# A change to a kernel

A Trainium2 kernel in raw Bass. Each change is traced through the code before it is run; then its result is given, and at the end why.

## The inputs

From the reference program:

~~~python
D_MODEL = 1024
BATCH = 1
SEQ = 1024
DEPTH = 1
DEC_BATCH = 1
DEC_SEQ = 64
PAST_LEN = 2048
CHUNK = 64
HEAD_DIM = 64
N_HEADS_A = 8
N_IDX_HEADS = 8
IDX_DIM = 64
TOPK_MAX = 256
N_HEADS_B = 8
N_KV_B = 2
GROUP_B = N_HEADS_B // N_KV_B
WINDOW = 128
WINDOW_CHUNKS = WINDOW // CHUNK
NUM_BUCKETS = 32
MAX_DISTANCE = 1024
D_FF = 4 * D_MODEL
EPS = 1e-6
Q_BLOCK = 128
NEG_INF = -1e30
WIDTH_A = N_HEADS_A * HEAD_DIM
WIDTH_B = N_HEADS_B * HEAD_DIM
SPLITS = (WIDTH_A, HEAD_DIM, HEAD_DIM, N_IDX_HEADS * IDX_DIM, IDX_DIM, N_IDX_HEADS,
          WIDTH_B, N_KV_B * HEAD_DIM, N_KV_B * HEAD_DIM, D_MODEL, D_MODEL)
IN_COLS = sum(SPLITS)
kernel_name = 'hybrid_stream_dsa_swa_step'
_drawn_inputs = setup_inputs
def setup_inputs(seed: int = 0) -> dict:
    key = jax.random.key(seed)
    ks = jax.random.split(key, 24)
    f32 = jnp.float32
    def nrm(k, shape, s):
        return jax.random.normal(k, shape, f32) * s
    w_c = min(WINDOW, PAST_LEN)
    return {
        'x_prompt': nrm(ks[0], (BATCH, SEQ, D_MODEL), 1.0),
        'x_sample': nrm(ks[1], (DEC_BATCH, DEC_SEQ, D_MODEL), 1.0),
        'cache_k_a': nrm(ks[2], (DEPTH, DEC_BATCH, PAST_LEN, HEAD_DIM), 1.0),
        'cache_v_a': nrm(ks[3], (DEPTH, DEC_BATCH, PAST_LEN, HEAD_DIM), 1.0),
        'cache_kidx': nrm(ks[4], (DEPTH, DEC_BATCH, PAST_LEN, IDX_DIM), 1.0),
        'cache_k_win': nrm(ks[5], (DEPTH, DEC_BATCH, w_c, N_KV_B, HEAD_DIM), 1.0),
        'cache_v_win': nrm(ks[6], (DEPTH, DEC_BATCH, w_c, N_KV_B, HEAD_DIM), 1.0),
        'c_prompt': nrm(ks[7], (BATCH, D_MODEL), 1.0),
        'c_sample': nrm(ks[8], (DEC_BATCH, D_MODEL), 1.0),
        'w_ada': nrm(ks[9], (DEPTH, D_MODEL, 6 * D_MODEL), 0.5 * D_MODEL ** -0.5),
        'b_ada': nrm(ks[10], (DEPTH, 6 * D_MODEL), 0.02),
        'g_norm1': 1.0 + nrm(ks[11], (DEPTH, D_MODEL), 0.05),
        'w_in': nrm(ks[12], (DEPTH, D_MODEL, IN_COLS), D_MODEL ** -0.5),
        'w_oa': nrm(ks[13], (DEPTH, WIDTH_A, D_MODEL), WIDTH_A ** -0.5),
        'w_ob': nrm(ks[14], (DEPTH, WIDTH_B, D_MODEL), WIDTH_B ** -0.5),
        'w_out': nrm(ks[15], (DEPTH, D_MODEL, D_MODEL), D_MODEL ** -0.5),
        'sinks': nrm(ks[16], (DEPTH, N_HEADS_B), 1.0),
        'rel_table': nrm(ks[17], (NUM_BUCKETS, N_HEADS_A + N_HEADS_B), 0.5),
        'g_norm2': 1.0 + nrm(ks[18], (DEPTH, D_MODEL), 0.05),
        'w_up': nrm(ks[19], (DEPTH, D_MODEL, D_FF), D_MODEL ** -0.5),
        'w_down': nrm(ks[20], (DEPTH, D_FF, D_MODEL), D_FF ** -0.5),
        'g_final': 1.0 + nrm(ks[21], (D_MODEL,), 0.05),
    }
def setup_inputs(seed=0):
    import zlib
    import numpy as np
    out = dict(_drawn_inputs(seed))
    spreads = {}
    factors = {'cache_k_a': 3.769,
     'cache_v_a': 3.176,
     'cache_kidx': 3.468,
     'sinks': 22.651,
     'rel_table': 4.677}
    for name, (base, spread) in spreads.items():
        noise = np.random.default_rng([zlib.crc32(name.encode()), seed]).standard_normal(out[name].shape)
        drawn = base * np.exp(spread * noise) if base else spread * noise
        out[name] = jnp.asarray(drawn.astype(out[name].dtype))
    for name, factor in factors.items():
        out[name] = (out[name] * factor).astype(out[name].dtype)
    return out
~~~

## The kernel

This version passes the check below. Parts that the changes do not touch are left out, as marked.

~~~python
from contextlib import ExitStack, contextmanager
import concourse.bass as bass
from concourse import mybir
F32 = mybir.dt.float32
F32R = mybir.dt.float32r
I32 = mybir.dt.int32
ALU = mybir.AluOpType
ACT = mybir.ActivationFunctionType
AX = mybir.AxisListType.X
P = 128
DM = 1024
SEQ = 1024
DEC = 64
PAST = 2048
CHUNK = 64
HD = 64
# ... lines 17 to 21 left out
NEG = -1e30
NEG_R = -float(2 ** 99 + 2 ** 98 + 2 ** 97)
IN_COLS = 4040
TOK = SEQ + DEC
KT = DM // P
NT = 9
NBLK = SEQ // P
SKEYS = PAST + DEC
GROUPS = [(0, 364), (364, 362), (726, 362)]
ACTW = KT * TOK
# ... lines 32 to 36 left out
T_QA, T_KV, T_QI, T_KI, T_QB, T_KB, T_VB, T_GATE, NTILE = 0, 4, 5, 9, 10, 14, 15, 16, 32
SEL_BLOCKS = list(range(2, NBLK))
SEL_OFF = {}
_o = 0
for _b in SEL_BLOCKS:
    SEL_OFF[_b] = _o
    _o += P * (_b + 1)
SEL_SAMPLE = _o
SEL_W = _o + SKEYS
NSEL = len(SEL_BLOCKS) + 1
Q0 = SEL_BLOCKS[0] * P
QTOK = TOK - Q0
# ... lines 49 to 63 left out
class Count:
    def __init__(self, n=0):
        self.n = n
    def next(self, k=1):
        self.n = self.n + k
        return self.n
# ... lines 70 to 78 left out
def attention_units():
    units = []
    for br in "ab":
        for pair in range(4):
            heads = [2 * pair, 2 * pair + 1]
# ... lines 84 to 92 left out
    piece = group = 0
    weighs = [0, 0]
    for n, u in enumerate(units + [None] * 4):
        if u:
# ... lines 97 to 103 left out
            for k0 in range(0, len(tiles), 4):
                u["groups"].append((group, weighs[group % 2], tiles[k0:k0 + 4]))
                weighs[group % 2] += 1
# ... lines 107 to 112 stand in the diff
def hybrid_step(nc, x_prompt, x_sample, cache_k_a, cache_v_a, cache_kidx, cache_k_win, cache_v_win,
                c_prompt, c_sample, w_ada, b_ada, g_norm1, w_in, w_oa, w_ob, w_out, sinks, rel_table,
                g_norm2, w_up, w_down, g_final, ident_in, swap_in, onehot_in,
                y_prompt, y_sample, k_a_p, v_a_p, kidx_p, k_win_p, v_win_p,
                k_a_s, v_a_s, kidx_s, k_win_s, v_win_s):
    with ExitStack() as ctx:
        ARENA, ARENA_AT = 53200, 16512
        ctx.enter_context(nc.sbuf_tensor("arena", [P, ARENA], F32))
        def at(name, shape, dt, off):
            size = 1
            for s in shape[1:]:
                size *= s
            assert off + size <= ARENA, name
            return nc.alloc_sbuf_tensor_at(name, shape, dt, offset=ARENA_AT + 4 * off)
        A, B, C = 0, 2 * ACTW, 4 * ACTW
# ... lines 128 to 133 left out
        def keep(name, shape, dt=F32):
            size = 1
            for s in shape[1:]:
                size *= s
            t = at(name, shape, dt, small[0])
            small[0] += -(-size // 8) * 8
            return t
# ... lines 141 to 148 stand in the diff
        gain1 = keep("gain1", [P, KT, 2])
        gain2 = keep("gain2", [P, KT, 2])
        vecT = keep("vecT", [P, 80])
# ... lines 152 to 157 stand in the diff
        key_bits = keep("key_bits", [P, NSEL], I32)
        bit = keep("bit", [P, 1], I32)
        cand = keep("cand", [P, NSEL], I32)
# ... lines 161 to 173 left out
        den = keep("den", [P, 4, 2])
        rden = keep("rden", [P, 4, 2])
        sink_b = keep("sink_b", [P, 8])
# ... lines 177 to 182 stand in the diff
        x_sq = at("x_sq", [P, DM], F32, B + 13312)
# ... lines 184 to 196 left out
        kidx_tok = at("kidx_tok", [P, NT, HD], F32, B + 8512)
        qI_hl = [at(f"qI_hl{s}", [P, 2 * QTOK], F32R, B + 9088 + 2 * QTOK * s) for s in range(2)]
# ... lines 199 to 205 stand in the diff
        half_sum = at("half_sum", [P, SKEYS], F32, B + 6336)
        count_dump = at("count_dump", [P, SEL_W], F32, B)
# ... lines 208 to 213 left out
        biasA = [at(f"biasA{s}", [P, SEQ], F32, B + 5504 + 1024 * s) for s in range(2)]
# ... lines 215 to 218 left out
        logit = [at(f"logit{s}", [P, 1024], F32, B + 10944 + 1024 * s) for s in range(3)]
# ... lines 220 to 225 stand in the diff
        y_lo = [at(f"y{b}_lo", [P, 4, TOK], F32R, A + ACTW * n + 4352) for n, b in enumerate("AB")]
        kAS_hi = at("kAS_hi", [P, PAST], F32R, A + ACTW)
        kAS_lo = at("kAS_lo", [P, PAST], F32R, A + ACTW + 2048)
        biasS = at("biasS", [P, SKEYS], F32, A + ACTW + 4096)
# ... lines 230 to 236 stand in the diff
        kBS_lo = at("kBS_lo", [P, 2, P], F32R, C + 4608)
        biasB = at("biasB", [P, 8, 2 * P], F32, C + SEL_W)
# ... lines 239 to 266 left out
        psum = ctx.enter_context(nc.psum_tensor("psum", [P, 8, 512], F32))
        psum_w = psum[:, :, :].rearrange("p b c -> p (b c)")
        def bank(b, n=512, rows=slice(0, P)):
            return psum_w[rows, 512 * b:512 * b + n]
# ... lines 271 to 274 left out
        def sem(name):
            if name not in names:
                names[name] = ctx.enter_context(nc.semaphore(name))
            return names[name]
        block = ctx.enter_context(nc.Block())
        units = attention_units()
# ... lines 281 to 283 left out
        NA = starts[4]
# ... lines 285 to 287 left out
        def turned_after(n):
            return [(p - 1, n - starts[p] - 1) for p in range(1, 8) if 1 <= n - starts[p] <= 3]
# ... lines 290 to 295 left out
        def lane_at(u, lane):
            return (512 if u["br"] == "a" else 256) * lane
        def piece_at(u, piece):
            return 1024 * (piece % 2) if u["br"] == "a" else 512 * ((piece - through(NA)) % 4)
        def reuses(u, piece):
# ... lines 301 to 306 stand in the diff
        def blocks(ap, n):
            return ap.rearrange("p (b c) -> p b c", c=min(n, P))
        def pair_slot(pair):
            return 0 if pair % 2 == 0 else (1 if pair < 4 else 2)
        def q_slot(hh):
# ... lines 312 to 317 stand in the diff
            pieces += [(NSEL - 1, pr, SEL_SAMPLE, c0, min(1024, SKEYS - c0)) for c0 in range(0, SKEYS, 1024)]
            pieces += [(n, 2 * pr + 1, SEL_OFF[b], 0, P * (b + 1)) for n, b in enumerate(SEL_BLOCKS)]
        NPIECE = len(pieces)
# ... lines 321 to 333 left out
        def q_groups(n):
            grp = pieces[n][0]
            last = TOK if grp == NSEL - 1 else P * (SEL_BLOCKS[grp] + 1)
# ... lines 337 to 344 left out
        def ada_out_at(j):
            return bank(6 + (NA + j) % 2, 512, slice(0, 2))[:, 2 * P:3 * P]
# ... lines 347 to 353 stand in the diff
        def sel_cols(n):
            if n < NSEL - 1:
                return slice(SEL_OFF[SEL_BLOCKS[n]], SEL_OFF[SEL_BLOCKS[n]] + P * (SEL_BLOCKS[n] + 1)), slice(0, P)
            return slice(SEL_SAMPLE, SEL_SAMPLE + SKEYS), slice(0, DEC)
        @block.sync
        def _(sp):
            jobs = Count()
            raw_in = sem("raw_in0"), sem("raw_in1")
            def twice(dst, make_src, signal):
                for half in range(2):
                    sp.dma_start(dst(slice(64 * half, 64 * half + 64)), make_src(half)).then_inc(signal, 16)
            sp.dma_start(ident[:, :], ident_in).then_inc(sem("ident_in"), 16)
            sp.dma_start(swap[:, :], swap_in).then_inc(sem("swap_in"), 16)
# ... lines 367 to 393 left out
                sp.wait_ge(sem("w_split"), jobs.next())
# ... lines 395 to 400 left out
            def load_in(t0, u, i=0):
                col = (t0 + u) * P - (56 if t0 >= T_QB else 0)
# ... lines 403 to 424 left out
            stored = sem("out_stored")
# ... lines 426 to 437 left out
            def load_q(hh):
                if hh:
                    sp.wait_ge(sem("q_split"), hh)
                row = T_QA * P + hh * HD if hh < 8 else T_QB * P + (hh - 8) * HD
                twice(lambda r: q_raw[r, :], lambda half: bass.AP(zT, row * TOK, [[TOK, HD], [1, TOK]]), sem("q_in"))
            def load_bias_a(pair):
                for half in range(2):
                    hh = 2 * pair + half
# ... lines 446 to 454 left out
                      sem("biasS_in"))
            for half in range(2):
                sp.dma_start(cacheA[:, :, half, :], cache_k_a[0, 0].rearrange("(t p) d -> p t d", p=P))\
                    .then_inc(sem("cacheA_in"), 16)
# ... lines 459 to 467 left out
            sp.wait_ge(sem("out_stored"), 32)
            load_q(0)
            sp.dma_start(cacheV[:, :, :], cache_v_a[0, 0].rearrange("(t p) d -> p t d", p=P)).then_inc(sem("cacheV_in"), 16)
# ... lines 471 to 473 left out
            for slot in range(2):
                sp.wait_ge(sem(f"z_stored{slot}"), 16 * 15)
            load_bias_s(0)
            sp.wait_ge(sem("tok_done"), 4)
            wide = lambda ap: ap[0, 0].rearrange("t g d -> t (g d)")
            for dst_p, dst_s, tok, c0 in ((k_a_p, k_a_s, kv_tok, 0), (v_a_p, v_a_s, kv_tok, HD)):
                sp.dma_start(rows(dst_p), tok[:, 0:NBLK, c0:c0 + HD]).then_inc(stored, 16)
                sp.dma_start(dst_s[0, 0], tok[0:DEC, NBLK, c0:c0 + HD]).then_inc(stored, 16)
            for dst_p, dst_s, cache, tok in ((k_win_p, k_win_s, cache_k_win, kb_tok), (v_win_p, v_win_s, cache_v_win, vb_tok)):
                t = 0 if tok is kb_tok else NBLK - 1
# ... lines 484 to 494 stand in the diff
                    load_bias_s(pair)
            sp.wait_ge(sem("kAS_lo_done"), 4)
            for half in range(2):
                r = slice(64 * half, 64 * half + 64)
                sp.dma_start(kwin_d[:, :, half, :], cache_k_win[0, 0]).then_inc(sem("kwin_in"), 16)
# ... lines 500 to 502 left out
            sp.wait_ge(sem("y_done"), NA)
            for half in range(2):
                r = slice(64 * half, 64 * half + 64)
                sp.dma_start(biasBS[r, :, :], bass.AP(relF, (8 + half) * RELS + REL0 - P - (DEC - 1),
                                                      [[1, DEC], [2 * RELS, 4], [1, 3 * CHUNK]])).then_inc(sem("biasBS_in"), 16)
# ... lines 508 to 565 left out
            sp.wait_ge(sem("out_stored"), 16 * 12)
        @block.gpsimd
        def _(pl):
            jobs = Count()
            raw_in = [Count(), Count()]
            hi_made = Count()
            pl.sem_inc(sem("w_split"), 2)
            def split(slot, dmas=1):
# ... lines 574 to 579 left out
                pl.tensor_tensor(w_lo[slot][:, :], w_raw[slot][:, :], w_hi[slot][:, :].bitcast(F32),
                                 ALU.subtract).then_inc(sem("w_split"), 1)
            def splits(trips, body, dmas=1):
                per = {jobs: body, hi_made: body, raw_in[0]: 8 * body * dmas, raw_in[1]: 8 * body * dmas}
                with loop(pl, trips, per):
                    for u in range(body):
                        split(u % 2, dmas)
            split(0)
            for t in range(NT):
                n = P if t < NBLK else DEC
                pl.wait_ge(sem("h_hi_done"), t + 1)
                pl.tensor_tensor(h_lo[:, :, t * P:t * P + n], h_f[t % 2][:, :, 0:n],
                                 h_hi[:, :, t * P:t * P + n].bitcast(F32), ALU.subtract).then_inc(sem("h_lo_done"), 1)
            for n in range(1, 6):
# ... lines 594 to 602 stand in the diff
                    .then_inc(sem("q_split"), 1)
                pl.wait_ge(sem("q_split"), hh + 1)
                if hh % 2 == 1:
                    pair = hh // 2
                    if pair >= 2:
                        pl.wait_ge(sem("piece_made"), through(starts[pair - 1]))
                    for half in range(2):
# ... lines 610 to 615 stand in the diff
        @block.tensor
        def _(pe):
            uses = Count()
            jobs = Count()
            def group_product(slot, kt, wk, wc, a_hi, a_lo, ak, c0, n, b, first=False, ready=None):
                whi = w_hi[slot][:, :].rearrange("p (k n) -> p k n", k=kt)
                wlo = w_lo[slot][:, :].rearrange("p (k n) -> p k n", k=kt)
                pe.wait_ge(sem("bank_free"), uses.next())
# ... lines 624 to 634 left out
                pe.wait_ge(sem("w_split"), 2 + jobs.next())
# ... lines 636 to 718 left out
            def beside_step(pr, step):
                g, k = divmod(step, KT)
                c0, m = GROUPS[g]
                slot = pr % 2
# ... lines 723 to 737 left out
            for step in range(4):
# ... lines 739 to 751 stand in the diff
                for cc in range(0, w, 512):
                    wc = min(512, w - cc)
# ... lines 754 to 776 left out
            def beside_last(q, g):
# ... lines 778 to 780 left out
                elif (q, g) == (0, 1):
                    pe.wait_ge(sem("tok_in1"), 16)
                    pe.wait_ge(sem("tok_done"), 1)
                    turn_tok([(0, 0, NBLK), (P, 1, NBLK - 1), (2 * P, 1, NBLK)])
                elif (q, g) == (0, 2):
                    pe.wait_ge(sem("tok_in2"), 16)
                    pe.wait_ge(sem("tok_done"), 2)
                    turn_tok([(P * t, 2, t) for t in range(NBLK)])
                elif (q, g) == (1, 0):
                    pe.wait_ge(sem("tok_done"), 3)
                    turn_tok([(0, 2, NBLK)])
            project_tile(0)
# ... lines 793 to 799 stand in the diff
                pair = u["pair"] + 4 * (u["br"] == "b")
                if u["blk"] is None:
                    pe.wait_ge(sem("q_pair_done"), 2 * (pair + 1))
                    queries = [q_pair[pair_slot(pair)][:, :]]
                else:
                    q0 = TOK - P - P * u["blk"]
                    hh = [8 * (u["br"] == "b") + h for h in u["heads"]]
                    pe.wait_ge(sem("q_split"), hh[-1] + 1)
                    queries = [q_hl[q_slot(h)][:, q0:q0 + P] for h in hh]
                g = u["pair"] // 2
                for piece, c0, w in u["pieces"]:
                    if reuses(u, piece) > 0:
                        pe.wait_ge(sem("piece_biased"), reuses(u, piece))
# ... lines 813 to 824 left out
                    else:
                        parts = [(0, P, kBS_hi[:, g, :], kBS_lo[:, g, :]),
                                 (P, DEC, kB_hi[:, g, SEQ:TOK], kB_lo[:, g, SEQ:TOK])]
                    for lane, q in enumerate(queries):
# ... lines 829 to 844 stand in the diff
                if u["br"] == "a":
                    tok = kv_tok[:, kb if u["blk"] is not None else NBLK, HD:P]
# ... lines 847 to 860 left out
            def weigh(u, g, before, tiles):
                s, k = g % 2, g // 2
                pe.wait_ge(sem(f"turn_read{s}"), k + 1)
                last = -(-u["w"] // P) - 1
# ... lines 865 to 869 left out
            def turn_outputs(pair, part):
                pe.wait_ge(sem("y_done"), starts[pair + 1])
                for g, tl in units[starts[pair + 1] - 1]["turn"][part:part + 1]:
                    s, k = g % 2, g // 2
                    pe.wait_ge(sem(f"turn_read{s}"), k)
                    for m, t in enumerate(tl):
# ... lines 876 to 881 stand in the diff
                    ins = pe.matmul(ada_out_at(j), siluT[:, k::KT], ada_c[j % 2][:, k, :],
                                    start=(k == 0), stop=(k == KT - 1))
                ins.then_inc(sem("ada_used"), 1)
            def weigh_all(u):
# ... lines 886 to 891 stand in the diff
                    weigh(u, g, before, tiles)
                    if k + 2 < len(groups):
                        turn_probs(u, groups[k + 2][0], groups[k + 2][2])
            def turn_cacheA(r):
                if r:
                    pe.wait_ge(sem("y_done"), r)
# ... lines 898 to 903 left out
            for u in units:
                n = u["n"]
                if 0 <= n - 1 - NA < NADA:
                    pe.wait_ge(sem("y_done"), n - 2)
# ... lines 908 to 911 left out
                if ahead(n):
# ... lines 913 to 924 stand in the diff
                    for g in range(2):
                        ins = pe.transpose(bank(0)[:, g * P:g * P + P], kwin_d[:, g, :, :].rearrange("p a d -> p (a d)"), ident[:, :])
# ... lines 927 to 995 left out
        def _(ac):
# ... lines 997 to 1003 left out
            ac.wait_ge(sem("rel_copied"), 1)
# ... lines 1005 to 1012 stand in the diff
                ac.sem_inc(sem(f"z_stored{s}"), (32, 16)[s])
            def ada_out(n, slot):
                ac.wait_ge(sem("ada_used"), n + 1)
                ac.activation(mod_rows[:, bass.ds(n * 512, 512)] if not isinstance(n, int) else mod_rows[:, n * 512:n * 512 + 512],
                              bank(6 + slot, 512, slice(0, 2)), ACT.Copy).then_inc(sem("ada_out"), 1)
# ... lines 1018 to 1054 left out
            def count_signs():
                ac.wait_ge(sem("thresh_ready"), passes.next())
                for g in range(DVE_SEL, NSEL):
                    c, r = sel_cols(g)
                    ins = ac.activation(sign_dump[g % 2][r, 0:c.stop - c.start], score[r, c], ACT.Sign, scale=-1.0,
                                        bias=thresh[r, g:g + 1].bitcast(F32), accum_out=count[r, g:g + 1])
                ins.then_inc(sem("signs_counted"), 1)
            def keys_hi(dst, src, read, value, signal):
                ac.wait_ge(sem(read), value)
                ac.activation(dst, src, ACT.Copy, scale=HD ** -0.5).then_inc(sem(signal), 1)
            for g, (c0, n) in enumerate(GROUPS):
                c = slice(c0, c0 + n)
                ac.wait_ge(sem("acc_full"), uses.next() + 1)
                ac.activation(kI_hi[0:64, c], bank(g, n, slice(0, 64)), ACT.Copy, scale=HD ** -0.5)
                ac.activation(kI_hi[64:P, c], bank(g, n, slice(0, 64)), ACT.Copy, scale=HD ** -0.5)
                ac.activation(z_out[0:HD + 8, 0, c], bank(g, n, slice(0, HD + 8)), ACT.Copy).then_inc(sem("kI_hi_done"), 1)
            keys_hi(kIS_hi[:, 0:1024], bank(6, 1024), "cacheI_turned", 1, "kIS_hi_done")
            def q_idx_hi(pair, g, b):
                ac.wait_ge(sem("acc_full"), uses.next() + 1)
# ... lines 1074 to 1080 stand in the diff
            for g in range(3):
                q_idx_hi(0, g, 3 + g)
            keys_hi(kIS_hi[:, 1024:2048], bank(6, 1024), "cacheI_turned", 2, "kIS_hi_done")
            def beside_out(pr, g):
# ... lines 1085 to 1088 left out
                ac.wait_ge(sem("acc_full"), uses.next() + 1)
                ac.activation(z_out[:, 1, c0:c0 + n], bank(4 + g, n), ACT.Copy).then_inc(sem("bank_free"), 1)
            for n, (grp, h, _, c0, w) in enumerate(pieces):
# ... lines 1092 to 1097 left out
                if n == LAST_SAMPLE + 2:
                    ac.wait_ge(sem("weighed"), LAST_SAMPLE + 1)
                    ac.activation(half_sum[0:DEC, :], score[DEC:P, SEL_SAMPLE:SEL_W], ACT.Copy).then_inc(sem("half_copied"), 1)
# ... lines 1101 to 1111 left out
            gate_tile(12)
# ... lines 1113 to 1119 stand in the diff
                if hh >= 4:
                    ac.wait_ge(sem("q_pair_done"), 2 * (hh // 2 - 1))
                    ac.wait_ge(sem("piece_made"), through(starts[hh // 2 - 1]))
                ac.activation(q_hl[q_slot(hh)][:, :], q_raw[:, ::-1], ACT.Copy).then_inc(sem("q_hi"), 1)
# ... lines 1124 to 1135 left out
            def copy_turned(g, before, n):
                if g % 2 == 0:
                    return
                ac.wait_ge(sem("turned1"), g // 2 + 1)
# ... lines 1140 to 1149 stand in the diff
                    ac.activation(blocks(y_hi[br][:, m, c0:c0 + n], n), forward(bank(4 + g % 2, n), n), ACT.Copy).then_inc(sem("turn_hi"), 1)
# ... lines 1151 to 1157 left out
            for u in units:
# ... lines 1159 to 1167 left out
                for pair in range(7):
                    for half in range(2):
# ... lines 1170 to 1176 stand in the diff
                    keys_hi(kBS_hi[:, :, :].rearrange("p g k -> p (g k)"), bank(0, 2 * P), "kwin_turned", 1, "kB_hi_done")
# ... lines 1178 to 1232 left out
        def _(dv):
            chain = Count()
            uses = Count()
            def link(ins):
                ins.then_inc(sem("dve_step"), 1)
                dv.wait_ge(sem("dve_step"), chain.next())
# ... lines 1239 to 1242 left out
            dv.tensor_tensor(siluT[:, :], vecT[:, 64:80], sig_c[:, :], ALU.mult).then_inc(sem("silu_done"), 1)
            dv.wait_ge(sem("sink_in"), 16)
            dv.tensor_copy(sink_pair[0:64, :], sink_b[0:64, 0::2])
            link(dv.tensor_copy(sink_pair[64:P, :], sink_b[64:P, 1::2]))
# ... lines 1247 to 1254 stand in the diff
            def gain(dst, part, norm):
# ... lines 1256 to 1287 left out
            def keys_lo(dst, src, hi, made, value, signal):
                dv.wait_ge(sem(made), value)
                dv.scalar_tensor_tensor(dst, src, HD ** -0.5, hi.bitcast(F32), ALU.mult, ALU.subtract).then_inc(sem(signal), 1)
# ... lines 1291 to 1298 left out
            def q_idx_lo(pair, g, b):
                dv.wait_ge(sem("qI_hi"), qs.next())
# ... lines 1301 to 1307 stand in the diff
                dv.sem_inc(sem("bank_free"), 1)
# ... lines 1309 to 1311 left out
            dv.wait_ge(sem("kidx_turned"), 1)
# ... lines 1313 to 1331 stand in the diff
                else:
                    dv.wait_ge(sem("weighed"), last_same(n) + 1)
# ... lines 1334 to 1340 stand in the diff
            def decode(dst, code):
# ... lines 1342 to 1407 left out
                dv.tensor_copy(tok[:, 0:NBLK, :].rearrange("p t c -> p (t c)"), bank(6, 1024)).then_inc(sem("tok_done"), 1)
# ... lines 1409 to 1412 left out
                dv.tensor_copy(tok[0:DEC, NBLK, :], bank(6, P, slice(0, DEC))).then_inc(sem("tok_done"), 1)
# ... lines 1414 to 1418 left out
            def inverse(u):
                s, L = ring(u), slice(0, u["lanes"])
                if u["br"] == "b":
                    dv.wait_ge(sem("den_made"), u["n"] - NA + 1)
                total = den if u["br"] == "b" else rsum
                dv.reciprocal(rden[:, s, L], total[:, s, L]).then_inc(sem("inverse_made"), 1)
            def biased(u, between=None):
# ... lines 1426 to 1429 left out
                if u["blk"] is None and n >= starts[1]:
                    m = [p["n"] for p in units if p["blk"] is None and p["n"] < n][-1]
                    for g, _, _ in units[m]["groups"][-2:]:
                        dv.wait_ge(sem(f"turned{g % 2}"), g // 2 + 1)
# ... lines 1434 to 1444 stand in the diff
                    dv.wait_ge(sem("biasBS_in"), 32)
                    biases = [biasBS[:, u["pair"], :]]
                for m, (piece, c0, w) in enumerate(u["pieces"]):
# ... lines 1448 to 1455 stand in the diff
                    inverse(between)
                dv.wait_ge(sem("piece_biased"), u["pieces"][-1][0] + 1)
# ... lines 1458 to 1469 left out
            def copy_turned(g, before, n):
                if g % 2:
                    return
                dv.wait_ge(sem("turned0"), g // 2 + 1)
# ... lines 1474 to 1484 stand in the diff
                n, s = u["n"], ring(u)
                pair = u["pair"] + 4 * (u["br"] == "b")
                y = y_tok[pair_slot(pair)]
                dv.wait_ge(sem("inverse_made"), n + 1)
                g, before, _ = u["groups"][-1]
# ... lines 1490 to 1499 left out
                    ins = dv.tensor_tensor(y[:, u["blk"], :].rearrange("p (l d) -> p l d", l=2),
                                           bank(6 + n % 2, P).rearrange("p (l d) -> p l d", l=2),
                                           rden[:, s, :].unsqueeze(2).broadcast_to([P, 2, HD]), ALU.mult)
                else:
                    c = HD * (u["heads"][0] % 2)
                    ins = dv.tensor_scalar(y[:, u["blk"], c:c + HD], bank(6 + n % 2, HD), rden[:, s, 0:1], None, ALU.mult)
                ins.then_inc(sem("y_done"), 1)
            biased(units[0])
            biased(units[1])
            for u in units:
# ... lines 1510 to 1517 left out
                if n < 4:
                    c = slice(512 * n, 512 * n + 512)
# ... lines 1520 to 1529 stand in the diff
                            kBS_hi[:, :, :].rearrange("p g k -> p (g k)"), "kB_hi_done", 2, "kB_lo_done")
# ... lines 1531 to 1668 left out
~~~

## The check

Each version is built for the chip and then run in the instruction-level simulator with its race detector on. The run must end, and the outputs must be finite and agree with the reference within bounds. A version can fail by a data race, a semaphore race, a deadlock, NaN or inf, wrong values, a read of memory that it has not written, or a refusal by the build. The simulator fills memory that was never written with NaN and refuses most reads of bytes that still belong to an earlier tile. The race detector takes semaphore waits and drains, with what follows from them, as order. Queue order serves between TensorE's matmuls and transposes, except in the row-tile case below; on another engine it does not order a compute instruction's write after an earlier compute instruction's read, whatever the distance. It also counts as data races, when nothing orders them, two engines on one PSUM bank and 32-partition quadrant, reads included; two matmuls from different row tiles of one tiling mode into one bank and quadrant; and two Pool instructions in which different Q7 cores both read or both write the same 16 partitions, the cores being counted from each operand's start partition. A wait on an engine's compute instruction covers its earlier compute instructions. Most reads of SBUF or PSUM bytes last written under another tensor's name are refused, padding included.

## Change 1, to the kernel above

~~~diff
--- before.py
+++ after.py
@@ -107,6 +107,9 @@
                 group += 1
         for m, last in enumerate(units[k] if 0 <= k < len(units) else None for k in (n - 2, n - 3, n - 4)):
             if last and last["blk"] is None:
+                if last["br"] == "a" and last["pair"] < 3:
+                    last.setdefault("turn", []).append((None, list(range(3 * m, 3 * m + 3))))
+                    continue
                 last.setdefault("turn", []).append((group, list(range(4 * m, min(4 * m + 4, NT)))))
                 group += 1
     return units
@@ -141,8 +144,6 @@
         ident = keep("ident", [P, P])
         swap_at = small[0]
         swap = keep("swap", [P, P])
-        swap_r = keep("swap_r", [P, P], F32R)
-        diag_r = keep("diag_r", [P, P], F32R)
         z_out_at = small[0]
         z_out = keep("z_out", [P, 2, TOK])
         modT = keep("modT", [P, 48, 2])
@@ -152,6 +153,7 @@
         sig_c = keep("sig_c", [P, 16])
         siluT = keep("siluT", [P, 16])
         w_tok = keep("w_tok", [P, NT, 8])
+        w_rev = keep("w_rev", [P, NT, 8])
         row_sq = keep("row_sq", [P, NT])
         row_rstd = keep("row_rstd", [P, NT])
         b_up = keep("b_up", [P, 2, 2])
@@ -177,6 +179,7 @@
         sink_pair = keep("sink_pair", [P, 4])
         nsink_b = keep("nsink_b", [P, 8])
         nsink_pair = keep("nsink_pair", [P, 4])
+        kb_tok = keep("kb_tok", [P, 2, P])
         ada_w = [at(f"ada_w{s}", [P, KT, 512], F32, B + 4096 * s) for s in range(2)]
         xT_out = [at(f"xT_out{s}", [P, KT, P], F32, B + 10240 + 1024 * s) for s in range(2)]
         h_f = [at(f"h_f{s}", [P, KT, P], F32, B + (12288, 14480)[s]) for s in range(2)]
@@ -199,7 +202,7 @@
         cacheI = at("cacheI", [P, 16, 2, HD], F32, B + 12416)
         relu_d = [at(f"relu_d{s}", [P, 1024], F32, B + 14464 + 1024 * s) for s in range(2)]
         score = at("score", [P, SEL_W], F32, C)
-        selmask = at("selmask", [P, SEL_W], F32R, C)
+        selmask = at("selmask", [P, SEL_W], F32, C)
         over = at("over", [P, SKEYS], F32, B)
         tie = at("tie", [P, SKEYS], F32, B + 2112)
         rank = at("rank", [P, SKEYS], F32, B + 4224)
@@ -220,6 +223,7 @@
         logit_b = [at(f"logit_b{s}", [P, 512], F32, B + 10944 + 512 * s) for s in range(4)]
         logit_s = at("logit_s", [P, SKEYS], F32, W)
         logit_w = at("logit_w", [P, 3 * CHUNK], F32, B + 6784)
+        bias_m = [at(f"bias_m{s}", [P, 1024], F32, (z_out_at, z_out_at + 1024, B + 14016)[s]) for s in range(3)]
         probT = [at(f"probT{s}", [P, 4 * P], F32, B + 15168 + 512 * s) for s in range(2)]
         y_tok = [at(f"y_tok{s}", [P, NT, P], F32, (B + 16192, W + 2112, B + 1152)[s]) for s in range(3)]
         y_hi = [at(f"y{b}_hi", [P, 4, TOK], F32R, A + ACTW * n) for n, b in enumerate("AB")]
@@ -230,7 +234,6 @@
         tok_raw = [at(f"tok_raw{m}", [P, (TOK, P + DEC, TOK)[m]], F32, B + (10944, 14208, 12032)[m]) for m in range(3)]
         kA_raw = at("kA_raw", [P, TOK], F32, B + 13120)
         cacheA = at("cacheA", [P, 16, 2, HD], F32, C + SEL_W)
-        kb_tok = at("kb_tok", [P, 2, P], F32, B + 14400)
         kB_hi = at("kB_hi", [P, 2, TOK], F32R, C)
         kB_lo = at("kB_lo", [P, 2, TOK], F32R, C + 2176)
         kBS_hi = at("kBS_hi", [P, 2, P], F32R, C + 4352)
@@ -301,6 +304,10 @@
             return piece - (1 if u["br"] == "a" else 3)
         mix_free = [max(g // 2 + 1 for g, _, _ in units[NU - 1]["groups"] + units[NU - 2]["groups"] + units[NU - 3]["groups"]
                         if g % 2 == s) for s in range(2)]
+        def y_spans(n, part):
+            at_ps = 512 * (6 + (n + 1) % 2) + P
+            spans = [(at_ps, 3 * P * part, 3 * P if part < 2 else 2 * P)]
+            return spans + ([(at_ps + 2 * P, SEQ, DEC)] if part == 2 else [])
         def forward(ap, n):
             blk = min(n, P)
             return ap.rearrange("p (b c) -> p b c", c=blk)[:, :, ::-1]
@@ -312,6 +319,13 @@
             return 2 * pair_slot(hh // 2) + hh % 2
         def through(n):
             return units[n - 1]["pieces"][-1][0] + 1
+        masked = {}
+        masked_pieces = []
+        for u in units[:NA]:
+            if u["blk"] is None or u["blk"] >= 2:
+                for piece, _, _ in u["pieces"]:
+                    masked[piece] = len(masked_pieces)
+                    masked_pieces.append(piece)
         pieces = []
         for pr in range(4):
             pieces += [(n, 2 * pr, SEL_OFF[b], 0, P * (b + 1)) for n, b in enumerate(SEL_BLOCKS)]
@@ -347,7 +361,7 @@
         def q_spans(g, odd):
             c0, n = GROUPS[g]
             a, e = max(c0, Q0), min(c0 + n, SEQ)
-            spans = [(a - c0, e - c0, (SEQ - Q0) * odd + a - Q0)]
+            spans = [(a - c0, e - c0, (SEQ - Q0) * odd + SEQ - e)]
             if c0 + n > SEQ:
                 spans.append((SEQ - c0, n, 2 * (SEQ - Q0) + DEC * odd))
             return spans
@@ -484,11 +498,13 @@
                 sp.dma_start(wide(dst_p), tok[:, t, :]).then_inc(stored, 16)
                 sp.dma_start(wide(dst_s)[P - DEC:P, :], tok[0:DEC, t + 1, :]).then_inc(stored, 16)
                 sp.dma_start(wide(dst_s)[0:P - DEC, :], wide(cache)[DEC:P, :]).then_inc(stored, 16)
+            load_q(2)
             sp.wait_ge(sem("cacheA_turned"), 4)
             sp.dma_start(biasB[:, :, :], bass.AP(relF, 8 * RELS + REL0 - P - (P - 1), [[1, P], [RELS, 8], [1, 2 * P]]))\
                 .then_inc(sem("biasB_in"), 16)
             for pair in range(1, 5):
-                load_q(2 * pair)
+                if pair > 1:
+                    load_q(2 * pair)
                 load_q(2 * pair + 1)
                 if pair < 4:
                     load_bias_a(pair)
@@ -594,9 +610,14 @@
                 split(n % 2)
             splits(2, 2)
             splits(3, 2)
-            splits(8, 2)
+            splits(7, 2)
             pl.wait_ge(sem("w_split"), 2 + jobs.n)
-            for hh in range(16):
+            pl.wait_ge(sem("mask_ready"), 1)
+            pl.tensor_scalar(selmask[:, :], selmask[:, :], -NEG_R, None, ALU.mult).then_inc(sem("mask_scaled"), 1)
+            splits(1, 2)
+            pl.wait_ge(sem("w_split"), 2 + jobs.n)
+            pl.wait_ge(sem("mask_scaled"), 1)
+            def split_q(hh):
                 q = q_hl[q_slot(hh)]
                 pl.wait_ge(sem("q_hi"), hh + 1)
                 pl.tensor_tensor(q[64:P, :], q_raw[64:P, ::-1], q[64:P, :].bitcast(F32), ALU.subtract)\
@@ -610,6 +631,48 @@
                         pl.tensor_copy(q_pair[pair_slot(pair)][:, 64 * half:64 * half + 64],
                                        q_hl[q_slot(hh - 1 + half)][:, 0:DEC].bitcast(F32)).then_inc(sem("q_pair_done"), 1)
                     pl.wait_ge(sem("q_pair_done"), hh + 1)
+            def bar_future(pair, half):
+                pl.wait_ge(sem(f"biasA_in{half}"), 16 * (pair + 1))
+                pl.memset(biasA[half][64:P, SEQ - CHUNK:SEQ], NEG).then_inc(sem(f"biasA_ready{half}"), 1)
+                pl.wait_ge(sem(f"biasA_ready{half}"), pair + 1)
+            def mask_bias(u):
+                for piece, c0, w in u["pieces"]:
+                    k = masked[piece]
+                    if k >= 3:
+                        pl.wait_ge(sem("piece_biased"), masked_pieces[k - 3] + 1)
+                    if u["blk"] is None:
+                        pl.wait_ge(sem("biasS_in"), 32 * (u["pair"] + 1))
+                        m0 = SEL_SAMPLE + c0
+                        ins = pl.tensor_tensor(bias_m[k % 3][:, 0:w], biasS[:, c0:c0 + w], selmask[:, m0:m0 + w], ALU.add)
+                    else:
+                        m0 = SEL_OFF[u["blk"]]
+                        for lane, h in enumerate(u["heads"]):
+                            c = lane_at(u, lane)
+                            ins = pl.tensor_tensor(bias_m[k % 3][:, c:c + w], biasA[h % 2][:, SEQ - w:SEQ],
+                                                   selmask[:, m0:m0 + w], ALU.add)
+                    ins.then_inc(sem("bias_masked"), 1)
+                    made.next()
+            made = Count()
+            split_q(0)
+            split_q(1)
+            for slot in range(2):
+                pl.wait_ge(sem(f"z_stored{slot}"), 16 * 15)
+            pl.wait_ge(sem("tok_done"), 4)
+            pl.wait_ge(sem("kA_lo_done"), 1)
+            split_after = {starts[hh // 2 - 1] + 7 + 3 * (hh % 2): hh for hh in range(2, 8)}
+            for u in units[:NA]:
+                m = u["n"] - starts[u["pair"]]
+                if m in (0, 4):
+                    if u["n"]:
+                        pl.wait_ge(sem("bias_masked"), made.n)
+                    bar_future(u["pair"], m // 4)
+                if u["blk"] is None or u["blk"] >= 2:
+                    mask_bias(u)
+                if u["n"] in split_after:
+                    pl.wait_ge(sem("bias_masked"), made.n)
+                    split_q(split_after[u["n"]])
+            for hh in range(8, 16):
+                split_q(hh)
             splits(4, 2, dmas=2)
             splits(4, 2)
             splits(8, 8)
@@ -739,13 +802,16 @@
                 beside_step(0, step)
             pe.wait_ge(sem("kIS_lo_done"), 2)
             pe.wait_ge(sem("w_tok_done"), 1)
+            pe.wait_ge(sem("swap_in"), 16)
+            pe.matmul(bank(7, 8 * NBLK + 4), swap[:, :], w_tok[:, :, :].rearrange("p t c -> p (t c)")[:, 0:8 * NBLK + 4],
+                      start=True, stop=True).then_inc(sem("w_turned"), 1)
             for n, (grp, h, _, c0, w) in enumerate(pieces):
                 pr, m = divmod(n, PER_PAIR)
                 pe.wait_ge(sem("qI_lo"), q_groups(n))
                 if n >= 2:
                     pe.wait_ge(sem("relu_done"), n - 1)
                 if grp < NSEL - 1:
-                    q0 = P * SEL_BLOCKS[grp] - Q0
+                    q0 = SEQ - P - P * SEL_BLOCKS[grp]
                     queries = qI_hl[pr % 2][:, (SEQ - Q0) * (h % 2) + q0:(SEQ - Q0) * (h % 2) + q0 + P]
                 else:
                     queries = qI_hl[pr % 2][:, 2 * (SEQ - Q0):2 * QTOK]
@@ -793,7 +859,7 @@
             project_tile(1)
             for q in range(2):
                 project_tile(q, between=lambda g, q=q: beside_last(q, g))
-            for name, v in (("tok_done", 4), ("kA_lo_done", 1), ("mask_ready", 1), ("cacheV_in", 16), ("cacheA_in", 32)):
+            for name, v in (("tok_done", 4), ("kA_lo_done", 1), ("cacheV_in", 16), ("cacheA_in", 32)):
                 pe.wait_ge(sem(name), v)
             pe.wait_ge(sem("bank_free"), uses.n + NBANK)
             def logits(u):
@@ -829,16 +895,8 @@
                         for cc, n, khi, klo in parts:
                             out0 = piece_at(u, piece) + lane_at(u, lane)
                             out = psum_w[:, out0 + cc:out0 + cc + n]
-                            masked = u["br"] == "a" and (u["blk"] is None or u["blk"] >= 2)
-                            diag = u["br"] == "a" and not masked and cc + n == w
                             pe.matmul(out, q, khi, start=True, stop=False)
-                            ins = pe.matmul(out, q, klo, start=False, stop=not (masked or diag))
-                            if masked:
-                                m0 = (SEL_SAMPLE if u["blk"] is None else SEL_OFF[u["blk"]]) + c0 + cc
-                                ins = pe.matmul(out, swap_r[:, :], selmask[:, m0:m0 + n], start=False, stop=True)
-                            if diag:
-                                ins = pe.matmul(psum_w[:, out0 + w - P:out0 + w], swap_r[:, :], diag_r[:, :],
-                                                start=False, stop=True)
+                            ins = pe.matmul(out, q, klo, start=False, stop=True)
                     ins.then_inc(sem("piece_made"), 1)
             def values(u, kb):
                 own = u["w"] - P * kb < P
@@ -876,6 +934,13 @@
                         n = P if t < NBLK else DEC
                         ins = pe.transpose(bank(4 + s)[:, m * P:m * P + n], y_tok[pair_slot(pair)][0:n, t, :], ident[0:n, 0:n])
                     ins.then_inc(sem(f"turned{s}"), 1)
+            def turn_outputs_a(n, pair, part):
+                pe.wait_ge(sem("y_done"), n)
+                for m, t in enumerate(units[starts[pair + 1] - 1]["turn"][part][1]):
+                    w = P if t < NBLK else DEC
+                    ins = pe.transpose(bank(6 + (n + 1) % 2)[:, (m + 1) * P:(m + 1) * P + w], y_tok[pair_slot(pair)][0:w, t, :],
+                                       ident[0:w, 0:w])
+                ins.then_inc(sem("y_turned"), 1)
             def ada_chunk(j):
                 pe.wait_ge(sem(f"ada_c_in{j % 2}"), 16 * (j // 2 + 1))
                 for k in range(KT):
@@ -886,6 +951,9 @@
                 groups = u["groups"]
                 if u["n"] >= 2:
                     pe.wait_ge(sem("y_done"), u["n"] - 1)
+                for pair, part in turned_after(u["n"] - 1):
+                    if pair < 3:
+                        pe.wait_ge(sem("y_turn_read"), 3 * pair + part + 1)
                 if 1 <= u["n"] <= 4:
                     pe.wait_ge(sem("kAS_lo_done"), u["n"])
                 for k, (g, before, tiles) in enumerate(groups):
@@ -913,12 +981,16 @@
                     logits(ahead(n))
                 if n < 4:
                     turn_cacheA(n)
+                for pair, part in turned_after(n):
+                    if pair < 3:
+                        turn_outputs_a(n, pair, part)
                 if n > NA:
                     weigh_all(units[n - 1])
                 if n < NA:
                     weigh_all(u)
                 for pair, part in turned_after(n):
-                    turn_outputs(pair, part)
+                    if pair >= 3:
+                        turn_outputs(pair, part)
                 if n + 1 == NA:
                     pe.wait_ge(sem("kwin_in"), 32)
                     pe.wait_ge(sem("piece_biased"), through(NA))
@@ -1005,8 +1077,6 @@
             ac.dma_start(relF.ap(), bias_rows[:, :]).then_inc(sem("rel_stored"), 16)
             ac.wait_ge(sem("vec_done"), 1)
             ac.activation(sig_c[:, :], vecT[:, 64:80], ACT.Sigmoid).then_inc(sem("sig_done"), 1)
-            ac.wait_ge(sem("swap_in"), 16)
-            ac.activation(swap_r[:, :], swap[:, :], ACT.Copy, scale=-NEG_R).then_inc(sem("swap_r_done"), 1)
             ac.sem_inc(sem("ada_out"), 1)
             ac.sem_inc(sem("bank_free"), NBANK)
             for s in range(2):
@@ -1074,7 +1144,7 @@
                 for odd in range(2):
                     r = slice(64 * odd, 64 * odd + 64)
                     for a, e, o in q_spans(g, odd):
-                        ins = ac.activation(qI_hl[pair % 2][r, o:o + e - a], bank(b, 512, r)[:, a:e], ACT.Copy)
+                        ins = ac.activation(qI_hl[pair % 2][r, o:o + e - a], bank(b, 512, r)[:, a:e][:, ::-1], ACT.Copy)
                 ins.then_inc(sem("qI_hi"), 1)
             ac.wait_ge(sem("xT_stored0"), 16 * 5)
             ac.wait_ge(sem("xT_stored1"), 16 * 4)
@@ -1113,7 +1183,7 @@
             gate_tile(13)
             ac.wait_ge(sem("selected"), NSEL)
             keys_hi(kA_hi[:, :], kA_raw[:, :], "kA_in", 32, "kA_hi_done")
-            ac.activation(selmask[DEC:P, SEL_SAMPLE:SEL_W], selmask[0:DEC, SEL_SAMPLE:SEL_W].bitcast(F32), ACT.Copy)\
+            ac.activation(selmask[DEC:P, SEL_SAMPLE:SEL_W], selmask[0:DEC, SEL_SAMPLE:SEL_W], ACT.Copy)\
                 .then_inc(sem("mask_ready"), 1)
             def q_hi(hh):
                 ac.wait_ge(sem("q_in"), 32 * (hh + 1))
@@ -1140,10 +1210,15 @@
                 if before:
                     ac.wait_ge(sem("probT_used1"), before)
                 ac.activation(probT[1][:, 0:n], bank(5, n), ACT.Copy).then_inc(sem("turn_read1"), 1)
+            def turn_hi_a(n, pair, part):
+                if pair == 0 and part == 0:
+                    ac.wait_ge(sem("out_stored"), 16 * 12)
+                ac.wait_ge(sem("y_turned"), 3 * pair + part + 1)
+                for at_ps, c0, w in y_spans(n, part):
+                    ins = ac.activation(blocks(y_hi[0][:, pair, c0:c0 + w], w), forward(psum_w[:, at_ps:at_ps + w], w), ACT.Copy)
+                ins.then_inc(sem("y_turn_hi"), 1)
             def turn_hi(pair, part):
                 br, m = divmod(pair, 4)
-                if pair == 0 and part == 0:
-                    ac.wait_ge(sem("out_stored"), 16 * 12)
                 for g, tl in units[starts[pair + 1] - 1]["turn"][part:part + 1]:
                     c0, n = tl[0] * P, min(4 * P, TOK - tl[0] * P)
                     ac.wait_ge(sem(f"turned{g % 2}"), g // 2 + 1)
@@ -1170,7 +1245,10 @@
                         if n == starts[pair] + (3 if n < NA else 1) + 3 * half:
                             q_hi(2 * pair + 2 + half)
                 for pair, part in turned_after(n):
-                    turn_hi(pair, part)
+                    if pair < 3:
+                        turn_hi_a(n, pair, part)
+                    else:
+                        turn_hi(pair, part)
                 if n + 1 == NA:
                     ac.wait_ge(sem("kB_in"), 32)
                     keys_hi(kB_hi[:, :, :], kB_raw[:, :, :], "piece_made", through(NA), "kB_hi_done")
@@ -1247,8 +1325,6 @@
             dv.tensor_scalar(nsink_b[:, :], sink_b[:, :], -1.0, None, ALU.mult)
             link(dv.tensor_scalar(nsink_pair[:, :], sink_pair[:, :], -1.0, None, ALU.mult))
             dv.sem_inc(sem("sink_ready"), 1)
-            link(dv.memset(diag_r[:, :].bitcast(F32), 0.0))
-            link(dv.memset(diag_r[0:64, 64:P].bitcast(F32), -1.0))
             def mod_out(c0, n, by_s):
                 for s in range(2):
                     link(dv.tensor_tensor(modT[:, c0:c0 + n, s], by_s[s], vecT[:, c0:c0 + n], ALU.add))
@@ -1301,7 +1377,7 @@
                 for odd in range(2):
                     r = slice(64 * odd, 64 * odd + 64)
                     for a, e, o in q_spans(g, odd):
-                        ins = dv.tensor_tensor(qI_hl[pair % 2][64 - 64 * odd:P - 64 * odd, o:o + e - a], bank(b, 512, r)[:, a:e],
+                        ins = dv.tensor_tensor(qI_hl[pair % 2][64 - 64 * odd:P - 64 * odd, o:o + e - a], bank(b, 512, r)[:, a:e][:, ::-1],
                                                qI_hl[pair % 2][r, o:o + e - a].bitcast(F32), ALU.subtract)
                 ins.then_inc(sem("qI_lo"), 1)
                 dv.wait_ge(sem("qI_lo"), qs.n)
@@ -1313,19 +1389,21 @@
             by_tile = bank(0, 1152).rearrange("p (t c) -> p t c", t=NT)
             dv.tensor_scalar(w_tok[:, 0:NBLK, :], by_tile[:, 0:NBLK, HD:HD + 8], 8 ** -0.5, None, ALU.mult)
             for odd in range(2):
-                dv.tensor_scalar(w_tok[64 * odd:64 * odd + 64, NBLK, 0:4], by_tile[0:DEC, NBLK, HD + odd:HD + 8:2], 8 ** -0.5,
+                dv.tensor_scalar(w_tok[64 - 64 * odd:P - 64 * odd, NBLK, 0:4], by_tile[0:DEC, NBLK, HD + odd:HD + 8:2], 8 ** -0.5,
                                  None, ALU.mult)
             dv.tensor_copy(kidx_tok[:, 0:NBLK, :], by_tile[:, 0:NBLK, 0:HD])
             dv.tensor_copy(kidx_tok[0:DEC, NBLK, :], by_tile[0:DEC, NBLK, 0:HD]).then_inc(sem("w_tok_done"), 1)
             dv.wait_ge(sem("w_tok_done"), 1)
             dv.sem_inc(sem("kidx_done"), 1)
+            dv.wait_ge(sem("w_turned"), 1)
+            link(dv.tensor_copy(w_rev[:, :, :].rearrange("p t c -> p (t c)")[:, 0:8 * NBLK + 4], bank(7, 8 * NBLK + 4)))
             for n, (grp, h, col, c0, w) in enumerate(pieces):
                 for pr, g in beside_at.get(n, []):
                     if pr < 3:
                         q_idx_lo(pr + 1, g, 4 + g)
                 out = score[:, col + c0:col + c0 + w]
                 tile = SEL_BLOCKS[grp] if grp < NSEL - 1 else NBLK
-                wt = w_tok[:, tile, h:h + 1]
+                wt = w_rev[:, tile, h:h + 1]
                 dv.wait_ge(sem("relu_done"), n + 1)
                 if last_same(n) is None:
                     dv.tensor_scalar(out, relu_d[n % 2][:, 0:w], wt, None, ALU.mult).then_inc(sem("weighed"), 1)
@@ -1334,7 +1412,7 @@
                     dv.scalar_tensor_tensor(out, relu_d[n % 2][:, 0:w], wt, out, ALU.mult, ALU.add).then_inc(sem("weighed"), 1)
                 if grp < NSEL - 1 and n == last_of[grp]:
                     dv.wait_ge(sem("weighed"), n + 1)
-                    link(dv.memset(score[0:64, col + w - 64:col + w], NEG))
+                    link(dv.memset(score[64:P, col + w - 64:col + w], NEG))
             dv.wait_ge(sem("half_copied"), 1)
             sc = score[0:DEC, SEL_SAMPLE:SEL_W]
             link(dv.tensor_tensor(sc, sc, half_sum[0:DEC, :], ALU.add))
@@ -1434,11 +1512,10 @@
                 if u["br"] == "a" and u["blk"] is not None:
                     c = slice(SEQ - P - P * u["blk"], SEQ)
                     for h in u["heads"]:
-                        dv.wait_ge(sem(f"biasA_in{h % 2}"), 16 * (u["pair"] + 1))
+                        dv.wait_ge(sem(f"biasA_ready{h % 2}"), u["pair"] + 1)
                     biases = [biasA[h % 2][:, c] for h in u["heads"]]
                 elif u["br"] == "a":
-                    dv.wait_ge(sem("biasS_in"), 32 * (u["pair"] + 1))
-                    biases = [biasS[:, :]]
+                    biases = [None]
                 elif u["blk"] is not None:
                     biases = [biasB[:, h, (P if u["blk"] == 0 else 0):2 * P] for h in u["heads"]]
                 else:
@@ -1448,8 +1525,14 @@
                     dv.wait_ge(sem("piece_made"), piece + 1)
                     for lane, bias in enumerate(biases):
                         o, at_ps = lane_at(u, lane) + c0, piece_at(u, piece) + lane_at(u, lane)
+                        if piece in masked:
+                            k = masked[piece]
+                            dv.wait_ge(sem("bias_masked"), k + 1)
+                            bias_here = bias_m[k % 3][:, lane_at(u, lane):lane_at(u, lane) + w]
+                        else:
+                            bias_here = bias[:, c0:c0 + w]
                         ins = dv.tensor_tensor_reduce(out=buffer(u)[:, o:o + w], in0=psum_w[:, at_ps:at_ps + w],
-                                                      in1=bias[:, c0:c0 + w], scale=1.0, scalar=-3e38, op0=ALU.add,
+                                                      in1=bias_here, scale=1.0, scalar=-3e38, op0=ALU.add,
                                                       op1=ALU.max, accum_out=mx[:, s, m + lane:m + lane + 1])
                     ins.then_inc(sem("piece_biased"), 1)
                 if between:
@@ -1474,11 +1557,17 @@
                 if before:
                     dv.wait_ge(sem("probT_used0"), before)
                 dv.tensor_copy(probT[0][:, 0:n], bank(4, n)).then_inc(sem("turn_read0"), 1)
+            def turn_lo_a(n, pair, part):
+                dv.wait_ge(sem("y_turn_hi"), 3 * pair + part + 1)
+                for at_ps, c0, w in y_spans(n, part):
+                    ins = dv.tensor_tensor(blocks(y_lo[0][:, pair, c0:c0 + w], w), forward(psum_w[:, at_ps:at_ps + w], w),
+                                           blocks(y_hi[0][:, pair, c0:c0 + w].bitcast(F32), w), ALU.subtract)
+                ins.then_inc(sem("y_turn_read"), 1)
             def turn_lo(pair, part):
                 br, m = divmod(pair, 4)
                 for g, tl in units[starts[pair + 1] - 1]["turn"][part:part + 1]:
                     c0, n = tl[0] * P, min(4 * P, TOK - tl[0] * P)
-                    dv.wait_ge(sem("turn_hi"), 3 * pair + part + 1)
+                    dv.wait_ge(sem("turn_hi"), 3 * (pair - 3) + part + 1)
                     dv.tensor_tensor(blocks(y_lo[br][:, m, c0:c0 + n], n), forward(bank(4 + g % 2, n), n),
                                      blocks(y_hi[br][:, m, c0:c0 + n].bitcast(F32), n), ALU.subtract).then_inc(sem(f"turn_read{g % 2}"), 1)
             def normalised(u):
@@ -1520,10 +1609,14 @@
                     keys_lo(kAS_lo[:, c], bank(6 + (n + 1) % 2), kAS_hi[:, c], "kAS_hi_done", n + 1, "kAS_lo_done")
                 for g, before, tiles in u["groups"][2:]:
                     copy_turned(g, before, P * len(tiles))
+                for pair, part in turned_after(n):
+                    if pair < 3:
+                        turn_lo_a(n, pair, part)
                 if n != NA:
                     normalised(u if n < NA else units[n - 1])
                 for pair, part in turned_after(n):
-                    turn_lo(pair, part)
+                    if pair >= 3:
+                        turn_lo(pair, part)
                 if n + 1 == NA:
                     keys_lo(kB_lo[:, :, :], kB_raw[:, :, :], kB_hi[:, :, :], "kB_hi_done", 1, "kB_lo_done")
                     keys_lo(kBS_lo[:, :, :].rearrange("p g k -> p (g k)"), bank(0, 2 * P),
~~~

### Trace

1. The hunks, in order.
 - `attention_units`: A pairs 0-2 give "turn" three parts of 3 tiles and no group number.
 - Keeps: `swap_r`, `diag_r` go; `w_rev`, `kb_tok` come. The old `kb_tok` at B+14400 goes.
 - `selmask` becomes F32. `bias_m` gets three 1024-word slots: `z_out_at`, `z_out_at+1024`, B+14016.
 - `y_spans`, `masked`, `masked_pieces` are new; `q_spans` reverses offsets.
 - SP issues `load_q(2)` earlier.
 - Pool: `splits(8,2)` becomes 7+1 around a scaling of `selmask`; `split_q`, `bar_future`, `mask_bias` and a unit loop are new.
 - PE: matmul of `swap` and `w_tok` into bank 7; mask matmuls removed; `turn_outputs_a` into banks 6/7 with `y_turned`.
 - ACT: `swap_r` removed, reversed `qI_hl`, `turn_hi_a`.
 - DVE: `w_rev`, memset on rows 64:P, bias from `bias_m`, `turn_lo_a`.

2. Does the mask row order still fit? Logit rows are reversed by `q_raw[:, ::-1]`. Now `bank(...)[:, a:e][:, ::-1]` reverses the index queries, and block b starts at SEQ-P-P*b: for b=7 this is 0, for b=2 it is 640. In the span that ends at SEQ, e=1024 gives o=0 for odd=0. The future chunk of the early half is then rows 64:P, as the new memset has it. For the sample, `w_rev[r]` = `w_tok[127-r]`; rows 0:64 need even heads in reversed token order, which `w_tok[64 - 64 * odd:...]` stores at 64:128 for odd=0. The values agree.

3. Is `w_rev` written before use? `w_tok` columns 0:68 are written on all rows before `w_tok_done`. PE waits for it and for `swap_in`; DVE waits for `w_turned` and links the copy. The bank was last printed as `bank(6, 1024)` for the index cache, covered by `kIS_lo_done` 2. What hidden code places at `swap_at` is left out; no guess.

4. Is the scale right? `diag_r` used -1.0 with `-NEG_R`, so the mask holds 0 or -1, and `selmask * -NEG_R` gives 0 or NEG_R. The sample half is copied before `mask_ready`, which Pool awaits. Adding NEG where the bias was barred gives about -2.1e30, finite. That closes.

5. Does holding back two weight splits block anything? The split total is 1+5+4+6+14+2 = 32. `gate_tile(13)` is tile 16+13 = 29, inside the first 30. `mask_ready` follows it on ACT, and tiles 30 and 31 belong to the last two projections. No cycle is seen.

6. Are the `bias_m` bytes free? Slots 0 and 1 take 2048 of the 2176 words of `z_out`; Pool waits for both `z_stored` at 240. Slot 2 is B+14016..15040. It overlaps `kA_raw` (ends 14208) and `tok_raw[1]` (ends 14400), read before `kA_lo_done` and `tok_done` 4, both awaited. `logit[2]` ends at 14016 and `probT` begins at 15168. These close for the printed tensors. Reuse of slot k%3 waits for `piece_biased` of masked piece k-3, which is its reader.

7. Are `biasA` accesses ordered? `bar_future` waits for the DMA, increments `biasA_ready`, then waits for it; DVE waits for the same semaphore. Before each one but the first, Pool waits `bias_masked >= made.n`, so earlier Pool reads are done. The first follows `split_q(1)`, which ends on `q_pair_done`. The unit order is in left-out lines; `m in (0, 4)` fits four units of head 0 before the first of head 1.

8. The Y transposes move to free columns of a value bank: `bank(6 + (n + 1) % 2)`, columns 128:512. PE waits `y_done >= n`, so the previous user has been read. ACT waits `y_turned`, DVE waits `y_turn_hi`, and the next unit's `weigh_all` waits `y_turn_read` before that bank is written again. With n=starts[p]+1..3 the counts are 3*pair+1..3. Pair 3 still uses groups, and its DVE count becomes `3 * (pair - 3)`, matching `turn_hi` beginning there.

9. Can the q handshake stall? `load_q(3)` needs `q_split` 3, made after masks of m=7; those need only the piece of m=2 biased. ACT at m=6 can proceed. In pair 3, ACT at m=6 needs q 9, so it needs `split_q(8)`, now after every mask of branch A. The sample's third mask needs the masked piece three before it biased, apparently m=9, which DVE reaches at its iteration 7. Whether ACT has copied unit m=6's transposed groups before its `q_hi` sits in lines 1159-1167, left out. A stall is possible, not shown.

10. Are Pool's own instructions ordered across cores? `mask_bias` works on all 128 partitions: core 4 writes 64-79, up to core 7 on 112-127. `split_q` writes `q[64:P, :]`, with operands starting at partition 64, so cores 0-3 serve those partitions. The Trainium skill's GPSIMD page says consecutive Pool instructions are no barrier between Q7 cores, and the check counts different cores writing the same 16 partitions as a race. Each switch therefore needs a completion wait.

11. Inside the loop that wait exists: `if u["n"] in split_after: pl.wait_ge(sem("bias_masked"), made.n)` before `split_q`. After it, `pl.wait_ge(sem("q_split"), hh + 1)` closes the return to full-width work. The last entry of `split_after` is hh=7 at starts[2]+7+3 = starts[2]+10.

12. Then the loop ends with `mask_bias` of the pair-3 sample: three masks for pieces of 1024, 1024 and 64 columns, into the three slots. Next come `for hh in range(8, 16): split_q(hh)`, with no wait on `bias_masked`. Does another wait order them? `split_q(8)` first waits `q_hi >= 9`. ACT makes the ninth `q_hi` at `n == starts[pair] + 3` with pair=3, half=0, about nine units before the sample. Its own waits are `q_in`, `q_pair_done` 6 and `piece_made` through starts[3], all older than these masks. The last slot wait, on masked piece k-3, covers only masks up to k-3. So the sample's three masks have no completion edge to `split_q(8)`.

13. Thus cores 4-7 may still be writing `bias_m[...][64:128]` while cores 0-3 write `q_hl[...][64:128]`. Distinct bytes do not help: the detector's rule counts partitions. The reads have the same pattern, `biasS`/`selmask` against `q_raw[64:P]`. The later `q_split` waits come after the offending instruction.

14. One more overlay: `kB_hi` over `selmask` waits on `piece_made` through NA. ACT's exponentials of those units, which follow DVE's biased pieces, would cover Pool's reads; those lines are left out.

15. Ranking: the missing order between the last `mask_bias` and `split_q(8)` holds on every schedule that reaches it, since no wait links them. The stall of step 9 rests on unseen placement. The forecast is a data race reported between two Pool instructions at the end of branch A.

Verdict before the run: it fails with a data race (chance of passing: 14 in 100).

### Result

The version deadlocked.

~~~text
DeadlockException: Deadlock detected!
simulate(): machine quiescent with 38 timeline(s) still parked — deadlock:
  Core 0: ACT waits for SP, SP waits for PL, PL waits for DVE, DVE waits for PE, PE waits for ACT.
  The program has branches, so an instruction said to be still to come may never run.
  Core 0: ACT is stuck at I-8650 (EventSemaphore, just before kernel.py:1193): q_in (Sem134) is 288 and must be >= 320. SP I-481 (
~~~

## Trying a fix

Step 9 found this stall: `q_in` 288 against 320 is `q_hi(9)`, whose load awaits `split_q(8)`. The repair must place that split between pair 3's masks, where pairs 0-2 have theirs. Step 12's missing `bias_masked` wait, at the loop's exit, is mended too.

~~~diff
--- before.py
+++ after.py
@@ -660,5 +660,5 @@
             pl.wait_ge(sem("tok_done"), 4)
             pl.wait_ge(sem("kA_lo_done"), 1)
-            split_after = {starts[hh // 2 - 1] + 7 + 3 * (hh % 2): hh for hh in range(2, 8)}
+            split_after = {starts[hh // 2 - 1] + 7 + 3 * (hh % 2): hh for hh in range(2, 10)}
             for u in units[:NA]:
                 m = u["n"] - starts[u["pair"]]
@@ -672,5 +672,6 @@
                     pl.wait_ge(sem("bias_masked"), made.n)
                     split_q(split_after[u["n"]])
-            for hh in range(8, 16):
+            pl.wait_ge(sem("bias_masked"), made.n)
+            for hh in range(10, 16):
                 split_q(hh)
             splits(4, 2, dmas=2)
~~~

Splits 8 and 9 now follow units `starts[3] + 7` and `starts[3] + 10`, the offsets that the run got past in pairs 0-2. Each is still made once, so `q_split` and `q_pair_done` keep their counts. The wait before split 10 orders the sample's masks across Q7 cores. No space changes. The remaining risk is a second fault in branch B or a reuse of `bias_m` bytes in left-out lines, which the deadlock hid. Chance of passing: 77 in 100.

The patched version passed the check.

The run confirms that moving splits 8 and 9 between pair 3's masks cures the deadlock without losing the masking on Pool; the patched version was not run on a chip. The `bias_masked` wait before split 10 was not tested alone. It is likely redundant, since split 10 waits for `q_hi` 11, issued at `starts[4] + 1`, and ACT waits for `kwin_turned` before that. PE makes the `kwin_d` transposes only after its `piece_biased` wait through `NA`, and so after the sample's masks; only the line that increments `kwin_turned` is left out.

## Why change 1 failed

The rule, from the code and the message, is that a handshake's producer may not sit behind work that its consumer, directly or through other engines, releases only after that handshake. Before the change Pool's query loop held no masks, so no split stood behind a Pool wait for `piece_biased`. A chip would hang too: the cycle consists of semaphore waits.

The trace in hindsight. Step 9 had the chain, then closed with "A stall is possible, not shown".

Its "apparently m=9" for the sample's third mask cannot be settled from the printed lines. That mask needs the last masked piece before the sample's three. Blocks 0 and 1 are not masked and the unit order is left out, so by the trace's own count of units the piece belongs to m=9, m=10 or m=11. With DVE two units ahead, as `biased(units[0])` and `biased(units[1])` before its loop suggest, it biases that piece at its iteration 7, 8 or 9, in each case after the unit 6 at which ACT is parked. The message has PE wait for ACT. The printed `turn_read1` wait in `weigh` is a wait of that kind, but the message as printed breaks off before it could name the one at which PE stood.

Step 15 ranks the race of steps 12 and 13 ahead of the stall and forecasts its report, but Pool never arrives at `split_q(8)`. The failing version does lack a `bias_masked` wait there; whether a race would be reported was not run. In the patched version such a wait stands before splits 8 and 9, inside the loop, and before split 10.

To carry over. When one in-order engine gains work that waits on a consumer, put each handshake it already served at its place in that order, and work out for each, the last round included, which unit the work in front of it needs finished and whether the consumer can let that unit finish before it waits on the handshake. Settle such a cycle before ranking a race that lies behind it.
